# A change to a kernel

A Trainium2 kernel in raw Bass. Each change is traced through the code before it is run; then its result is given, and at the end why.

## The inputs

From the reference program:

~~~python
D_MODEL = 1024
BATCH = 1
SEQ = 256
DEPTH = 2
MLA_HEADS = 8
MLA_Q_LORA = 256
MLA_KV_LORA = 128
MLA_NOPE = 64
MLA_ROPE = 32
MLA_V = 64
MLA_WIDTH = MLA_HEADS * MLA_V
DIFF_HEADS = 4
DIFF_HEAD_DIM = 64
DIFF_WIDTH = DIFF_HEADS * 2 * DIFF_HEAD_DIM
DIFF_ROT = DIFF_HEAD_DIM // 4
ROPE_THETA = 500000.0
Q_BLOCK = 128
DEEPNORM_ALPHA = (2 * DEPTH) ** 0.25
DEEPNORM_BETA = (8 * DEPTH) ** -0.25
LN_EPS = 1e-5
RMS_EPS = 1e-6
IN_SPLITS = (MLA_Q_LORA, MLA_KV_LORA, MLA_ROPE, MLA_WIDTH,
             DIFF_WIDTH, DIFF_WIDTH, DIFF_WIDTH, DIFF_WIDTH, 2 * D_MODEL)
IN_COLS = sum(IN_SPLITS)
GRID_W = 64
CTX_LEN = 256
N_MIXERS = 2
N_HEADS = 16
N_KV_HEADS = 4
HEAD_DIM = 64
GROUP = N_HEADS // N_KV_HEADS
Q_WIDTH = N_HEADS * HEAD_DIM
KV_WIDTH = N_KV_HEADS * HEAD_DIM
WINDOW = 128
BLOCK = 128
SPAN = BLOCK + 2 * WINDOW
ROPE_BASE = 10000.0
AXIS_DIM = HEAD_DIM // 2
FOURIER_GROUPS = 4
FOURIER_GROUP_CH = D_MODEL // FOURIER_GROUPS
D_FF = 2816
N_MOD = 9
NEG_INF = -1e30
def setup_inputs(seed=0):
    out = dict(first_inputs(seed))
    for name, value in second_inputs(seed + 1).items():
        if name != "x":
            out[name + "_2"] = value
    return out
def setup_inputs(seed=0):
    import zlib
    import numpy as np
    out = dict(_drawn_inputs(seed))
    spreads = {}
    factors = {'g_q': 8.0,
     'w_q_up': 3.138,
     'g_kv': 8.0,
     'w_kv_up': 2.707,
     'diff_lambda': 3.002,
     'g_diff': 8.0,
     'w_branch_a': 2.687,
     'b_merge': 8.0,
     'mod_b_2': 4.091,
     'attn_bqkv_2': 8.0,
     'attn_sink_2': 8.0}
    for name, (base, spread) in spreads.items():
        noise = np.random.default_rng([zlib.crc32(name.encode()), seed]).standard_normal(out[name].shape)
        drawn = base * np.exp(spread * noise) if base else spread * noise
        out[name] = __import__('jax').numpy.asarray(drawn.astype(out[name].dtype))
    for name, factor in factors.items():
        out[name] = (out[name] * factor).astype(out[name].dtype)
    return out
~~~

## The kernel

This version passes the check below. Parts that the changes do not touch are left out, as marked.

~~~python
import math
from contextlib import ExitStack, contextmanager
import numpy as np
import concourse.bass as bass
from concourse import mybir
F32 = mybir.dt.float32
F32R = mybir.dt.float32r
ACT = mybir.ActivationFunctionType
ALU = mybir.AluOpType
AX = mybir.AxisListType
P = 128
TOK = 256
NT = TOK // P
D = 1024
KD = D // P
LAYERS = 2
Q_LORA, KV_LORA, ROPE = 256, 128, 32
HEADS, NOPE, DV = 8, 64, 64
QK = NOPE + ROPE
DHEADS, DD = 4, 64
DROT = DD // 4
LOW = Q_LORA + KV_LORA + ROPE
WIDE = 4608
GATE_A, Q_D, K_D, V_D, GATE_B, GATES = 0, 512, 1024, 1536, 2048, 2560
# ... lines 25 to 29 left out
AH, AKV, AD = 16, 4, 64
QKV = AH * AD + 2 * AKV * AD
# ... lines 32 to 39 left out
MOD_COLS = N_MOD * KD
MOD_CHUNKS = N_MOD * D // 512
CTX_CHUNKS = 5 * D // 512
# ... lines 43 to 49 left out
MOD_RING = 2
ACC = ["acc0", "acc1", "acc2", "acc3"]
TURN = ["turn0", "turn1"]
SCORE = ["score0", "score1"]
BANKS = ACC + TURN + SCORE
C_LAT, C_CTX, G_Q, G_KV, G_DIFF, N_SMALL = 0, KD, 2 * KD, 2 * KD + 4, 2 * KD + 6, 2 * KD + 8
class Counts:
    def __init__(self):
        self.value, self.steps = {}, {}
    def next(self, name, n=1):
        self.value[name] = self.value.get(name, 0) + n
        self.steps[name] = self.steps.get(name, 0) + n
        return self.value[name]
    def now(self, name):
        return self.value.get(name, 0)
    @contextmanager
    def loop(self, eng, times, per):
        before, steps = dict(self.value), dict(self.steps)
# ... lines 68 to 76 left out
def program(nc, a, out, blocks=2):
    with ExitStack() as ctx:
        scope = [ctx]
        def sb(name, shape, dt=F32):
            return scope[0].enter_context(nc.sbuf_tensor(name, shape, dt))
        def sem(name):
            return ctx.enter_context(nc.semaphore(name))
        bank = {b: ctx.enter_context(nc.psum_tensor(b, [P, 512], F32)) for b in BANKS}
        raw = sb("raw", [P, RAW_SLOTS, LOAD])
        w_hi = sb("w_hi", [P, SPLIT_SLOTS, PIECE], F32R)
        w_lo = sb("w_lo", [P, SPLIT_SLOTS, PIECE], F32R)
        x = sb("x", [P, NT, D])
# ... lines 89 to 96 stand in the diff
        ln_rows = sb("ln_rows", [P, 2, D])
        cols = sb("cols", [P, N_SMALL])
        modb = sb("modb", [P, LAYERS, MOD_COLS])
        mod_lat = sb("mod_lat", [P, LAYERS, MOD_COLS])
        mod_ctx = sb("mod_ctx", [P, MOD_COLS])
        silu_c = sb("silu_c", [P, 2 * KD])
        sink = sb("sink", [P, AH])
        neg_sink = sb("neg_sink", [P, AH])
        lam_const = sb("lam_const", [P, 2 * LAYERS])
# ... lines 106 to 112 stand in the diff
        inv_std = sb("inv_std", [P, NT, 2])
        mean_factor = sb("mean_factor", [P, 1])
        eps = sb("eps", [P, 1])
        turned = sb("turned", [P, 2, 512])
        squares = turned[:].rearrange("p s n -> p (s n)").bitcast(mybir.dt.bfloat16).rearrange("p (t n) -> p t n", t=NT)
# ... lines 118 to 125 left out
        wide = sb("wide", [P, NT, WIDE])
        work = sb("work", [P, 3072])
        v_a = sb("v_a", [P, NT, HEADS * DV])
# ... lines 129 to 138 left out
        row_inv = sb("row_inv", [P, HEADS, 4])
        diff_sq = sb("diff_sq", [P, DHEADS * NT])
# ... lines 141 to 144 left out
        probs = work[:, 0:2048].rearrange("p (s n) -> p s n", s=4)
        probsT = work[:, 2048:3072].rearrange("p (s k q) -> p s k q", s=2, k=NT)
        lam_rows = work[:, 0:LAYERS * 4 * DD]
        lam_prod = work[:, 512:512 + LAYERS * 2 * DD].rearrange("p (a d) -> p a d", d=DD)
        modb_rows = work[0:MOD_COLS, 1024:1024 + LAYERS * P].rearrange("p (l n) -> p l n", l=LAYERS)
        small_rows = work[0:N_SMALL, 1536:1536 + P]
# ... lines 151 to 167 left out
        qkv = sb("qkv", [P, NT, QKV])
# ... lines 169 to 177 left out
        att_inv = sb("att_inv", [P, AH, NT])
# ... lines 179 to 187 left out
        att_probs = att_work[:, 0:2048].rearrange("p (s t n) -> p s t n", s=2, t=NT)
        att_probsT = att_work[:, 2048:4096].rearrange("p (s t k q) -> p s t k q", s=2, t=NT, k=4)
        full = {b: sem(b + "_full") for b in BANKS}
        moved = {b: sem(b + "_moved") for b in BANKS}
# ... lines 192 to 199 left out
        small_in = sem("small_in")
# ... lines 201 to 203 left out
        mod_in = [sem(f"mod_in{s}") for s in range(MOD_RING)]
        mod_step = sem("mod_step")
        ctx_step = sem("ctx_step")
# ... lines 207 to 221 left out
        diff_sq_ready = sem("diff_sq_ready")
# ... lines 223 to 240 left out
        exps_ready = sem("exps_ready")
        block = ctx.enter_context(nc.Block())
        @block.sync
        def _(sp):
            c = Counts()
# ... lines 246 to 251 stand in the diff
                return (slot_at[0] - 1) % RAW_SLOTS
            def load(view, src):
                s = slot()
                dst = view(raw[:, s, :])
                half = dst.shape[1] // 2
                for rows in (slice(0, half), slice(half, 2 * half)):
                    sp.dma_start(dst[:, rows, :], src[:, rows, :]).then_inc(raw_in[s], 16)
# ... lines 259 to 287 left out
            def ffn(l, j):
                def up(at):
                    for k in (0, 4):
                        s = slot()
                        dst = raw[:, s, :].rearrange("p (k h n) -> p k h n", k=4, h=2)
                        for h in range(2):
                            sp.dma_start(dst[:, :, h, :], w_up[l, j, :, k:k + 4, h, at]).then_inc(raw_in[s], 16)
# ... lines 295 to 367 left out
        def _(pe):
# ... lines 369 to 374 left out
            def take(b):
                pe.wait_ge(moved[b], c.next(b))
                return bank[b]
            def landed(*names):
                for b in names:
                    pe.wait_ge(moved[b], c.now(b) + 1)
            def next_turn():
                turn_at[0] += 1
                return TURN[(turn_at[0] - 1) % 2]
# ... lines 384 to 387 left out
            def turn(src):
                after = []
                for g in range(4):
# ... lines 391 to 396 left out
                    m.then_inc(full[b], 1)
# ... lines 398 to 412 left out
                    m.then_inc(piece_done, 1)
            def mod_sum(ctx_too):
                pe.wait_ge(mod_step, c.next("mod", 8) + 2 * MOD_RING)
# ... lines 416 to 422 stand in the diff
            pe.wait_ge(small_in, 16 * 8)
            b = next_turn()
            dst = take(b)
            for l in range(LAYERS):
                m = nc.tensor.transpose(dst[:, l * MOD_COLS:(l + 1) * MOD_COLS], modb_rows[:, l, :],
                                        ident[0:MOD_COLS, 0:MOD_COLS])
            m.then_inc(full[b], 1)
            b = next_turn()
            m = nc.tensor.transpose(take(b)[:, 0:N_SMALL], small_rows, ident[0:N_SMALL, 0:N_SMALL])
            m.then_inc(full[b], 1)
            per = {"piece": 64, "x": 2, "turn0": 19, "turn1": 19, "acc0": 16, "acc1": 16, "acc2": 10, "acc3": 10,
                   "score0": 8, "score1": 17, "mod": 72, "low": 1, "q": 1, "k": 1, "rot": 1, "probs": DHEADS, "y": 1, "merged": 1}
            with c.loop(pe, LAYERS, per):
# ... lines 436 to 445 left out
                for tiles in (range(2), range(2, 3)):
# ... lines 447 to 452 left out
                    m.then_inc(full[b], 1)
# ... lines 454 to 471 left out
                def turn_heads(src, width, n):
                    for u in range(n):
# ... lines 474 to 479 left out
                        m.then_inc(full[b], 1)
# ... lines 481 to 488 left out
                def scores(h):
                    b = SCORE[h % 2]
                    dst = take(b)
                    for t in range(NT):
                        m = nc.tensor.matmul(dst[:, t * TOK:t * TOK + TOK], qkT[0:QK, h, t * P:t * P + P],
                                             qkT[0:QK, HEADS + h, :], start=True, stop=True)
                    m.then_inc(full[b], 1)
                def turn_probs(p):
                    b = next_turn()
                    dst = take(b)
                    for kt in range(NT):
                        for t in range(NT):
                            m = nc.tensor.transpose(dst[:, kt * TOK + t * P:kt * TOK + t * P + P],
                                                    p[:, t * TOK + kt * P:t * TOK + kt * P + P], ident[:])
                    m.then_inc(full[b], 1)
                    return b
                def values(h, turned_in, v, width):
                    landed(turned_in)
                    b = ACC[h % 2]
                    dst = take(b)
                    for t in range(NT):
                        for kt in range(NT):
                            m = nc.tensor.matmul(dst[:, t * width:(t + 1) * width], probsT[:, h % 2, kt, t * P:t * P + P],
# ... lines 512 to 523 stand in the diff
                        dst = take(b)
                        r = slice(m_ * DD, m_ * DD + DD)
                        for t in range(NT):
                            m = nc.tensor.matmul(dst[:, t * TOK:t * TOK + TOK], qkdT[r, h, t * P:t * P + P],
# ... lines 528 to 538 stand in the diff
                             else wide[:, t, GATE_B + (k - 4) * P:GATE_B + (k - 4) * P + P])
                for n in range(2):
                    project(ACC[0:2], 2, k0=0, after=after)
# ... lines 542 to 548 left out
            def gate_rows():
                pe.wait_ge(diag_ready, c.next("diag"))
                for n in range(2):
                    b = SCORE[n]
                    nc.tensor.matmul(take(b)[:], ones[:], gate_diag[:, 4 * n:4 * n + 4, :], start=True, stop=True).then_inc(full[b], 1)
            def ffn(src, mods):
                after = turn(lambda t, k: src[:, t, k * P:k * P + P])
                def turn_hidden(half):
# ... lines 557 to 563 left out
                    m.then_inc(full[b], 1)
# ... lines 565 to 590 left out
            def attention():
# ... lines 592 to 596 left out
                def pairs(src):
# ... lines 598 to 602 left out
                    m.then_inc(full[b], 1)
# ... lines 604 to 612 left out
                landed(*TURN)
                def scores(h):
                    r = slice(h % 2 * AD, h % 2 * AD + AD)
                    for t in range(NT):
# ... lines 617 to 634 stand in the diff
                    for t in range(NT):
                        for kt in range(4):
                            o = AKV * AD + g
                            v = qkv[:, kt, AH * AD + o:AH * AD + o + AD] if kt < 2 else ctx_kv[:, kt - 2, o:o + AD]
# ... lines 639 to 644 stand in the diff
                    project(ACC[2 * n:2 * n + 2], 4, after=after if n == 0 else None)
            def fourier():
                turn(lambda t, k: x[:, t, k * P:k * P + P])
                landed(*TURN)
                pe.wait_ge(dft_in, 32)
                for t in range(NT):
                    for g in range(FGROUPS):
# ... lines 652 to 655 left out
                        m.then_inc(full[b], 1)
# ... lines 657 to 659 left out
                for g in range(FGROUPS):
# ... lines 661 to 667 left out
                    m.then_inc(full[b], 1)
# ... lines 669 to 685 left out
        def _(act):
# ... lines 687 to 698 left out
            def filled(b):
                act.wait_ge(full[b], c.next(b))
                return bank[b]
# ... lines 702 to 706 left out
            def next_turn():
                turn_at[0] += 1
                return TURN[(turn_at[0] - 1) % 2]
# ... lines 710 to 714 left out
            def turn_by_feature(slot, scales):
                src = filled(next_turn())
                for i, (scale, shift) in enumerate(scales):
                    at = slice(i * TOK, i * TOK + TOK)
                    if shift is None:
                        m = nc.scalar.activation(turned[:, slot, at], src[:, at], ACT.Copy, scale=scale)
# ... lines 721 to 737 stand in the diff
            b = next_turn()
            step(nc.scalar.activation(cols[:], filled(b)[:, 0:N_SMALL], ACT.Copy))
            nc.scalar.activation(silu_c[:], cols[:, 0:2 * KD], ACT.Silu).then_inc(moved[b], 1)
            act.wait_ge(lam_ready, 1)
            nc.scalar.activation(lam_sum[:], lam_sum[:], ACT.Exp).then_inc(lam_exp, 1)
            def inverse_root(ready, name, value, done):
                act.wait_ge(ready, c.next(name))
                nc.scalar.activation(value, value, ACT.Sqrt).then_inc(done, 1)
            def norm_root(x=x):
                for t in range(NT):
                    act.wait_ge(mean_ready, c.next("mean"))
                    step(nc.scalar.activation(squares[:, t, :], x[:, t, :], ACT.Square, bias=neg_mean[:, t:t + 1],
                                              accum_out=square_sum[:, t:t + 1]))
# ... lines 751 to 755 left out
            with c.loop(act, LAYERS, per):
# ... lines 757 to 767 left out
                for t in range(NT):
                    nc.scalar.activation(work[:, t * 512:t * 512 + Q_LORA], low[:, t, 0:Q_LORA], ACT.Square,
                                         accum_out=low_sq[:, t:t + 1])
                    m = nc.scalar.activation(work[:, t * 512 + Q_LORA:t * 512 + 384], low[:, t, Q_LORA:Q_LORA + KV_LORA], ACT.Square,
                                             accum_out=low_sq[:, 2 + t:3 + t])
# ... lines 773 to 787 left out
                for half in range(2):
                    for t in range(NT):
# ... lines 790 to 792 left out
                        nc.scalar.activation(v_a[:, t, half * 256:half * 256 + 256].rearrange("p (h n) -> p h n", n=DV),
                                             kv[:, :, NOPE:NOPE + DV], ACT.Copy).then_inc(moved[b], 1)
# ... lines 795 to 798 left out
                nc.scalar.activation(wide[:, :, GATE_B:GATE_B + 512], wide[:, :, GATE_B:GATE_B + 512], ACT.Silu).then_inc(silu_ready, 1)
                nc.scalar.preload_act_table(ACT.Sigmoid)
                act.wait_ge(bias_added, c.next("bias"))
                nc.scalar.activation(wide[:, :, GATES:GATES + 2048], wide[:, :, GATES:GATES + 2048], ACT.Sigmoid).then_inc(gates_ready, 1)
                nc.scalar.preload_act_table(ACT.Exp)
                for u in range(12):
                    b = next_turn()
                    if u % 2 == 0:
                        dst, width = (qkT[0:QK, 2 * u:2 * u + 2, :], QK) if u < 8 else (qkdT[:, 2 * (u - 8):2 * (u - 8) + 2, :], P)
                        nc.scalar.activation(dst.rearrange("p h n -> p (h n)"), filled(b)[0:width, :], ACT.Copy).then_inc(moved[b], 1)
                    else:
                        c.next(b)
                def exps(b, p, rows, h, m_, scale):
                    for t in range(NT):
                        m = nc.scalar.activation(p[:, t * TOK:t * TOK + TOK], bank[b][:, t * TOK:t * TOK + TOK], ACT.Exp,
                                                 bias=neg_max[:, h, 2 * m_ + t:2 * m_ + t + 1], scale=scale,
                                                 accum_out=row_sum[:, h, 2 * m_ + t:2 * m_ + t + 1])
                    m.then_inc(moved[b], 1)
                for h in range(HEADS):
                    c.next(ACC[h % 2])
                    c.next(next_turn())
                    act.wait_ge(max_ready, c.next("max"))
                    exps(SCORE[h % 2], probs[:, h % 4, :], None, h, 0, MLA_SCALE)
                def diff_exps(h):
# ... lines 823 to 838 stand in the diff
                for g in range(2):
                    turn_by_feature(g, [(gains[:, 3:4], None)] * 2)
                split(8)
# ... lines 842 to 846 left out
            def gate_rows():
                for n in range(2):
                    nc.scalar.activation(gate_row[:, n * 512:n * 512 + 512], filled(SCORE[n])[:], ACT.Copy).then_inc(moved[SCORE[n]], 1)
            def turn_modulated(mod, j):
                act.wait_ge(moved["score1"], c.now("score1") + 1)
# ... lines 852 to 887 left out
            def attention():
# ... lines 889 to 901 left out
                def exps(h):
# ... lines 903 to 908 left out
                for h in range(AH):
                    if h + 1 < AH:
                        exps(h + 1)
                    for t in range(NT):
                        b = next_turn()
                        if t == 0:
                            nc.scalar.activation(att_probsT[:, h % 2, t, :, :].rearrange("p k q -> p (k q)"), filled(b)[:], ACT.Copy).then_inc(moved[b], 1)
# ... lines 916 to 923 left out
            def fourier():
                for g in range(4):
                    c.next(next_turn())
                for t in range(NT):
                    for g in range(FGROUPS):
                        b = ACC[g]
                        if g % 2 == 0:
                            nc.scalar.activation(spectrum[:, t, g, :], filled(b)[:], ACT.Copy).then_inc(moved[b], 1)
# ... lines 932 to 952 left out
        def _(dve):
            c = Counts()
            split_at, turn_at = [0], [0]
            nc.vector.memset(raw[:, 0:2, :].rearrange("p s (k n) -> p s k n", k=4)[:, :, :, LOW:512], 0.0).then_inc(piece_done, SPLIT_SLOTS)
            nc.vector.memset(ones[:], 1.0).then_inc(lo_ready, RAW_PIECES)
            for i, b in enumerate(BANKS):
# ... lines 959 to 964 stand in the diff
                for _ in range(n):
                    i = split_at[0]
                    split_at[0] += 1
# ... lines 968 to 973 left out
            def filled(b):
                dve.wait_ge(full[b], c.next(b))
                return bank[b]
            def products(n):
                dve.wait_ge(piece_done, c.next("piece", n) + SPLIT_SLOTS)
            def next_turn():
                turn_at[0] += 1
                return TURN[(turn_at[0] - 1) % 2]
# ... lines 982 to 1006 left out
            dve.wait_ge(small_in, 16 * 8)
# ... lines 1008 to 1023 left out
            def layer_norm(update, scratch, x=x, ready=x_ready, rows=32):
                for t in range(NT):
                    update(t)
                    nc.vector.scalar_tensor_tensor(out=neg_mean[:, t:t + 1], in0=x_sum[:, t, 0:1], scalar=x_sum[:, t, 1:2],
                                                   in1=mean_factor[:], op0=ALU.add, op1=ALU.mult).then_inc(mean_ready, 1)
                dve.wait_ge(ln_in, c.next("ln", rows))
                for t in range(NT):
# ... lines 1031 to 1035 left out
                    nc.vector.scalar_tensor_tensor(out=x[:, t, :], in0=scratch(t), scalar=inv_std[:, t, 1:2], in1=ln_rows[:, 1, :],
                                                   op0=ALU.mult, op1=ALU.add).then_inc(ready, 1)
            def mod_feature(k, ctx_too):
                s = k // 2 % MOD_RING
# ... lines 1040 to 1059 stand in the diff
                        done += 1
            def mod_store(l, at, ctx_too):
                src = filled("score1")
                if ctx_too:
                    nc.vector.tensor_tensor(mod_ctx[:, at], src[:, 4:8], modb[:, l, at], ALU.add)
                nc.vector.tensor_tensor(mod_lat[:, l, at], src[:, 0:4], modb[:, l, at], ALU.add).then_inc(moved["score1"], 1)
# ... lines 1066 to 1069 left out
            with c.loop(dve, LAYERS, per) as l:
# ... lines 1071 to 1077 left out
                nc.vector.tensor_scalar(low_inv[:, 2:4], low_sq[:, 2:4], 1.0 / KV_LORA, RMS_EPS, ALU.mult, ALU.add).then_inc(low_var, 1)
# ... lines 1079 to 1082 left out
                step(nc.vector.reciprocal(low_inv[:], low_inv[:]))
                for t in range(NT):
                    nc.vector.tensor_scalar(low[:, t, 0:Q_LORA], low[:, t, 0:Q_LORA], low_inv[:, t:t + 1], None, ALU.mult)
# ... lines 1086 to 1096 stand in the diff
                dve.wait_ge(moved["acc3"], c.next("acc3 moved", 6) + 1)
                for t in range(NT):
                    m = rotate(q_a[:, t, :].rearrange("p (h n) -> p h n", n=QK)[:, :, NOPE:QK], HEADS,
# ... lines 1100 to 1118 left out
                for u in range(12):
                    b = next_turn()
                    if u % 2:
                        dst, width = (qkT[0:QK, 2 * u:2 * u + 2, :], QK) if u < 8 else (qkdT[:, 2 * (u - 8):2 * (u - 8) + 2, :], P)
                        nc.vector.tensor_copy(dst.rearrange("p h n -> p (h n)"), filled(b)[0:width, :]).then_inc(moved[b], 1)
# ... lines 1124 to 1126 left out
                def maxima(h, banks, scale):
# ... lines 1128 to 1131 left out
                    step(m)
                    n = 2 * len(banks)
                    nc.vector.tensor_scalar(neg_max[:, h, 0:n], row_max[:, h, 0:n], -scale, None, ALU.mult).then_inc(max_ready, 1)
# ... lines 1135 to 1140 stand in the diff
                    if h + 1 < HEADS:
                        maxima(h + 1, [SCORE[(h + 1) % 2]], MLA_SCALE)
# ... lines 1143 to 1153 stand in the diff
                    if h + 1 < DHEADS:
                        maxima(h + 1, SCORE, DIFF_SCALE)
                    for b in SCORE:
# ... lines 1157 to 1160 left out
                    for t in range(NT):
                        m = nc.vector.tensor_scalar(p0[:, t, :], p0[:, t, :], row_inv[:, h, t:t + 1], None, ALU.mult)
                    step(m)
                    for t in range(NT):
                        m = nc.vector.scalar_tensor_tensor(out=p0[:, t, :], in0=p1[:, t, :], scalar=row_inv[:, h, 2 + t:3 + t],
# ... lines 1166 to 1177 stand in the diff
                for h in range(DHEADS):
                    for t in range(NT):
                        y = wide[:, t, GATE_B + h * P:GATE_B + h * P + P]
                        m = nc.vector.tensor_scalar(y, y, diff_inv[:, NT * h + t:NT * h + t + 1], None, ALU.mult)
# ... lines 1182 to 1188 left out
                for n in range(2):
                    split_and_mod(4)
                    products(4)
                    for i, b in enumerate(ACC):
                        gate = wide[:, i % 2, GATES + i // 2 * D + n * 512:GATES + i // 2 * D + n * 512 + 512]
                        nc.vector.tensor_tensor(gate, bank[b][:], gate, ALU.mult).then_inc(moved[b], 1)
                    dve.wait_ge(moved["acc3"], c.next("acc3 moved", 2 if n == 0 else 1) + 1)
                    for t in range(NT):
                        g1 = wide[:, t, GATES + n * 512:GATES + n * 512 + 512]
                        m = nc.vector.tensor_tensor(g1, g1, wide[:, t, GATES + D + n * 512:GATES + D + n * 512 + 512], ALU.add)
                    if n == 0:
                        mod_store(0, bass.ds(l * 16 + 4 * CTX_CHUNKS, 4), False)
# ... lines 1201 to 1209 stand in the diff
                    for n in range(2):
                        xs = x[:, t, n * 512:n * 512 + 512]
                        b = ACC[2 * n + t]
                        nc.vector.scalar_tensor_tensor(out=xs, in0=xs, scalar=DEEPNORM, in1=bank[b][:], op0=ALU.mult, op1=ALU.add,
                                                       accum_out=x_sum[:, t, n:n + 1]).then_inc(moved[b], 1)
# ... lines 1215 to 1220 left out
            def gate_rows(mod, j, factor):
                dve.wait_ge(moved["score1"], c.now("score1") + 1)
# ... lines 1223 to 1229 left out
            def post_norm(x, ready, rows=32):
                dve.wait_ge(moved["score1"], c.now("gate"))
                def update(t):
                    halves = [slice(0, 512), slice(512, D)]
                    for n, at in enumerate(halves):
                        b = ACC[2 * n + t]
                        nc.vector.tensor_tensor(gated[:, t, at], bank[b][:], gate_row[:, at], ALU.mult).then_inc(moved[b], 1)
# ... lines 1237 to 1287 left out
            def attention():
# ... lines 1289 to 1297 left out
                for b in ACC[0:2]:
                    dve.wait_ge(moved[b], c.now(b + " moved") + 1)
# ... lines 1300 to 1304 left out
                for n in range(3):
                    split(4)
                    products(4)
                    for t in range(NT):
                        b = ACC[(2 if n % 2 == 0 else 0) + t]
                        nc.vector.tensor_tensor(qkv[:, t, n * 512:n * 512 + 512], bank[b][:], qkv_bias[:, n * 512:n * 512 + 512], ALU.add).then_inc(moved[b], 1)
                acc_uses(1, 2)
                for b in ACC:
                    dve.wait_ge(moved[b], c.now(b + " moved") + 1)
# ... lines 1314 to 1334 left out
                for u in range(8):
                    b = next_turn()
                    if u % 2:
                        dst = kT[:, 2:4, TOK:] if u < 2 else qT[:, 2 * (u - 2):2 * (u - 2) + 2, :] if u < 6 else kT[:, 2:4, 0:TOK]
                        nc.vector.tensor_copy(dst, filled(b)[:].rearrange("p (h n) -> p h n", h=2)).then_inc(moved[b], 1)
                    else:
                        c.next(b)
                def maxima(h):
                    for t in range(NT):
                        b = SCORE[t]
                        nc.vector.tensor_tensor_reduce(out=att_probs[:, h % 2, t, :], in0=filled(b)[:], in1=band[:, t, :], scale=1.0,
# ... lines 1346 to 1351 stand in the diff
                        maxima(h + 1)
                    dve.wait_ge(exps_ready, c.next("exps"))
                    step(nc.vector.tensor_tensor(att_inv[:, h, :], att_sum[:, h, :], sink_exp[:, h, :], ALU.add))
                    step(nc.vector.reciprocal(att_inv[:, h, :], att_inv[:, h, :]))
                    for t in range(NT):
                        b = next_turn()
                        if t:
# ... lines 1359 to 1369 stand in the diff
                products(8)
                post_norm(x, x_ready)
            def fourier():
                lat = mod_lat[:, 1, :]
                dve.wait_ge(moved["score1"], c.now("score1") + 1)
# ... lines 1375 to 1383 left out
                for t in range(NT):
                    for g in range(FGROUPS):
                        b = ACC[g]
                        if g % 2:
                            nc.vector.tensor_copy(spectrum[:, t, g, :], filled(b)[:]).then_inc(moved[b], 1)
# ... lines 1389 to 1409 left out
def shape_constants():
    at = np.arange(TOK)
# ... lines 1412 to 1442 left out
~~~

## The check

Each version is built for the chip and then run in the instruction-level simulator with its race detector on. The run must end, and the outputs must be finite and agree with the reference within bounds. A version can fail by a data race, a semaphore race, a deadlock, NaN or inf, wrong values, a read of memory that it has not written, or a refusal by the build. The simulator fills memory that was never written with NaN and refuses most reads of bytes that still belong to an earlier tile.

## Change 1, to the kernel above

~~~diff
--- before.py
+++ after.py
@@ -89,8 +89,8 @@
         xT_hi = sb("xT_hi", [P, KD, TOK], F32R)
         xT_lo = sb("xT_lo", [P, KD, TOK], F32R)
         mod_raw = sb("mod_raw", [P, MOD_RING, 2, 512])
-        acc_lat = sb("acc_lat", [P, 512])
-        acc_ctx = sb("acc_ctx", [P, 512])
+        acc_lat = sb("acc_lat", [P, 2, 512])
+        acc_ctx = sb("acc_ctx", [P, 2, 512])
         ident = sb("ident", [P, P])
         ones = sb("ones", [P, P])
         tables = sb("tables", [P, NT, 2 * ROPE + 2 * DROT + 2 * AD])
@@ -106,7 +106,7 @@
         neg_lam = sb("neg_lam", [P, LAYERS])
         diff_gain = sb("diff_gain", [P, LAYERS])
         gains = sb("gains", [P, 4])
-        free = sb("free", [P, len(BANKS) + 2])
+        free = sb("free", [P, len(BANKS) + 3])
         neg_mean = sb("neg_mean", [P, NT])
         x_sum = sb("x_sum", [P, NT, 2])
         square_sum = sb("square_sum", [P, NT])
@@ -246,6 +246,17 @@
             slot_at = [0]
             sp.dma_start(x[:], a["x"][0].rearrange("(t p) d -> p t d", p=P)).then_inc(x_in, 16)
             sp.dma_start(ident[:], a["ident"]).then_inc(x_in, 16)
+            sp.dma_start(lam_rows, a["diff_lambda"].rearrange("l a d -> (l a d)").partition_broadcast(P)).then_inc(small_in, 16)
+            sp.dma_start(sink[:], a["attn_sink_2"][0].partition_broadcast(P)).then_inc(small_in, 16)
+            for at, n, src in (
+                (C_LAT, KD, a["c_2"].rearrange("a (k p) -> (a k) p", p=P)),
+                (C_CTX, KD, a["c_ctx_2"].rearrange("(k p) -> k p", p=P)),
+                (G_Q, 4, a["g_q"].rearrange("l (k p) -> (l k) p", p=P)),
+                (G_KV, 2, a["g_kv"]),
+                (G_DIFF, 2, a["g_diff"]),
+            ):
+                sp.dma_start(small_rows[at:at + n, :], src).then_inc(small_in, 16)
+            sp.dma_start(modb_rows, a["mod_b_2"].rearrange("l (v p) -> v l p", p=P)).then_inc(small_in, 16)
             def slot():
                 slot_at[0] += 1
                 sp.wait_ge(lo_ready, 2 * c.next("load"))
@@ -416,7 +427,7 @@
                 dst = take("score1")
                 for i, acc in enumerate((acc_lat, acc_ctx) if ctx_too else (acc_lat,)):
                     for j in range(4):
-                        m = nc.tensor.matmul(dst[:, 4 * i + j:4 * i + j + 1], acc[:, j * P:j * P + P], ones[:, 0:1],
+                        m = nc.tensor.matmul(dst[:, 4 * i + j:4 * i + j + 1], acc[:, 1, j * P:j * P + P], ones[:, 0:1],
                                              start=True, stop=True)
                 m.then_inc(full["score1"], 1)
             pe.wait_ge(x_in, 32)
@@ -512,12 +523,16 @@
                                                  v(kt), start=kt == 0, stop=kt == NT - 1)
                     m.then_inc(full[b], 1)
                 scores(0)
+                turned_in = {}
+                head_values = lambda h: values(h, turned_in[h], lambda kt: v_a[:, kt, h * DV:h * DV + DV], DV)
                 for h in range(HEADS):
                     ready = c.now(SCORE[h % 2]) + 1
                     if h + 1 < HEADS:
                         scores(h + 1)
                     pe.wait_ge(moved[SCORE[h % 2]], ready)
-                    values(h, turn_probs(probs[:, h % 4, :]), lambda kt: v_a[:, kt, h * DV:h * DV + DV], DV)
+                    turned_in[h] = turn_probs(probs[:, h % 4, :])
+                    if h:
+                        head_values(h - 1)
                 def diff_scores(h):
                     for m_ in range(2):
                         b = SCORE[m_]
@@ -528,11 +543,16 @@
                                                  qkdT[r, DHEADS + h, :], start=True, stop=True)
                         m.then_inc(full[b], 1)
                 diff_scores(0)
+                head_values(HEADS - 1)
+                diff_values = lambda h: values(h, turned_in[h], lambda kt: wide[:, kt, V_D + h * P:V_D + h * P + P], P)
                 for h in range(DHEADS):
                     if h + 1 < DHEADS:
                         diff_scores(h + 1)
                     pe.wait_ge(diff_probs, c.next("probs"))
-                    values(h, turn_probs(probs[:, h % 2 * 2, :]), lambda kt: wide[:, kt, V_D + h * P:V_D + h * P + P], P)
+                    turned_in[h] = turn_probs(probs[:, h % 2 * 2, :])
+                    if h:
+                        diff_values(h - 1)
+                diff_values(DHEADS - 1)
                 landed(*ACC[0:2])
                 pe.wait_ge(y_ready, c.next("y"))
                 after = turn(lambda t, k: wide[:, t, GATE_A + k * P:GATE_A + k * P + P] if k < 4
@@ -617,18 +637,7 @@
                         b = SCORE[t]
                         nc.tensor.matmul(take(b)[:], qT[r, h // 2, t * P:t * P + P], kT[r, h // (AH // AKV), :],
                                          start=True, stop=True).then_inc(full[b], 1)
-                scores(0)
-                for h in range(AH):
-                    if h + 1 < AH:
-                        scores(h + 1)
-                    pe.wait_ge(exps_ready, c.next("exps"))
-                    for t in range(NT):
-                        b = next_turn()
-                        dst = take(b)
-                        for kt in range(4):
-                            m = nc.tensor.transpose(dst[:, kt * P:kt * P + P], att_probs[:, h % 2, t, kt * P:kt * P + P], ident[:])
-                        m.then_inc(full[b], 1)
-                    landed(*TURN)
+                def values(h):
                     b = ACC[h % 2]
                     dst = take(b)
                     g = h // (AH // AKV) * AD
@@ -639,6 +648,21 @@
                             m = nc.tensor.matmul(dst[:, t * AD:t * AD + AD], att_probsT[:, h % 2, t, kt, :], v,
                                                  start=kt == 0, stop=kt == 3)
                     m.then_inc(full[b], 1)
+                scores(0)
+                for h in range(AH):
+                    if h + 1 < AH:
+                        scores(h + 1)
+                    pe.wait_ge(exps_ready, c.next("exps"))
+                    for t in range(NT):
+                        b = next_turn()
+                        dst = take(b)
+                        for kt in range(4):
+                            m = nc.tensor.transpose(dst[:, kt * P:kt * P + P], att_probs[:, h % 2, t, kt * P:kt * P + P], ident[:])
+                        m.then_inc(full[b], 1)
+                    if h:
+                        values(h - 1)
+                landed(*TURN)
+                values(AH - 1)
                 landed(*ACC[0:2])
                 after = turn(lambda t, k: qkv[:, t, k * P:k * P + P])
                 for n in range(2):
@@ -721,17 +745,6 @@
                     else:
                         m = nc.scalar.activation(turned[:, slot, at], src[:, at], ACT.Identity, bias=shift, scale=scale)
                 m.then_inc(turn_scaled, 1)
-            act.dma_start(lam_rows, a["diff_lambda"].rearrange("l a d -> (l a d)").partition_broadcast(P)).then_inc(small_in, 16)
-            act.dma_start(sink[:], a["attn_sink_2"][0].partition_broadcast(P)).then_inc(small_in, 16)
-            for at, n, src in (
-                (C_LAT, KD, a["c_2"].rearrange("a (k p) -> (a k) p", p=P)),
-                (C_CTX, KD, a["c_ctx_2"].rearrange("(k p) -> k p", p=P)),
-                (G_Q, 4, a["g_q"].rearrange("l (k p) -> (l k) p", p=P)),
-                (G_KV, 2, a["g_kv"]),
-                (G_DIFF, 2, a["g_diff"]),
-            ):
-                act.dma_start(small_rows[at:at + n, :], src).then_inc(small_in, 16)
-            act.dma_start(modb_rows, a["mod_b_2"].rearrange("l (v p) -> v l p", p=P)).then_inc(small_in, 16)
             b = next_turn()
             nc.scalar.activation(modb[:].rearrange("p l v -> p (l v)"), filled(b)[:, 0:LAYERS * MOD_COLS],
                                  ACT.Copy).then_inc(moved[b], 1)
@@ -823,16 +836,20 @@
                     act.wait_ge(max_ready, c.next("max"))
                     for m_ in range(2):
                         exps(SCORE[m_], probs[:, h % 2 * 2 + m_, :], None, h, m_, DIFF_SCALE)
+                def diff_squares(h):
+                    src = filled(ACC[h % 2])
+                    for t in range(NT):
+                        m = nc.scalar.activation(turned[:, h % 2, t * P:t * P + P], src[:, t * P:t * P + P], ACT.Square,
+                                                 accum_out=diff_sq[:, NT * h + t:NT * h + t + 1])
+                    m.then_inc(diff_sq_ready, 1)
                 diff_exps(0)
                 for h in range(DHEADS):
                     if h + 1 < DHEADS:
                         diff_exps(h + 1)
                     c.next(next_turn())
-                    src = filled(ACC[h % 2])
-                    for t in range(NT):
-                        m = nc.scalar.activation(turned[:, h % 2, t * P:t * P + P], src[:, t * P:t * P + P], ACT.Square,
-                                                 accum_out=diff_sq[:, NT * h + t:NT * h + t + 1])
-                    m.then_inc(diff_sq_ready, 1)
+                    if h:
+                        diff_squares(h - 1)
+                diff_squares(DHEADS - 1)
                 nc.scalar.preload_act_table(ACT.Sqrt)
                 inverse_root(diff_var, "diff_var", diff_inv[:], diff_std)
                 turn_plain(xT_hi, range(2))
@@ -959,6 +976,7 @@
                 nc.vector.memset(free[:, i:i + 1], 0.0).then_inc(moved[b], 1)
             nc.vector.memset(free[:, len(BANKS):len(BANKS) + 1], 0.0).then_inc(x_ready, 2)
             nc.vector.memset(free[:, len(BANKS) + 1:len(BANKS) + 2], 0.0).then_inc(mod_step, 2 * MOD_RING)
+            nc.vector.memset(free[:, len(BANKS) + 2:len(BANKS) + 3], 0.0).then_inc(ctx_step, 1)
             nc.vector.memset(eps[:], LN_EPS)
             nc.vector.memset(mean_factor[:], -1.0 / D)
             def split(n=1):
@@ -1040,20 +1058,22 @@
                 if k % 2 == 0:
                     dve.wait_ge(mod_in[s], 16 * c.next(f"mod_in{s}"))
                 w = mod_raw[:, s, k % 2, :]
-                for acc, done, name, at, free_at in ((acc_ctx, ctx_step, "mod_ctx", C_CTX, 0), (acc_lat, mod_step, "mod", C_LAT, 2 * MOD_RING)):
+                for acc, done, name, at, free_at in ((acc_ctx, ctx_step, "mod_ctx", C_CTX, 1), (acc_lat, mod_step, "mod", C_LAT, 2 * MOD_RING)):
                     if acc is acc_ctx and not ctx_too:
                         continue
                     by = silu_c[:, at + k:at + k + 1]
+                    dve.wait_ge(done, c.now(name) + free_at)
                     if k == 0:
-                        m = nc.vector.tensor_scalar(acc[:], w, by, None, ALU.mult)
+                        m = nc.vector.tensor_scalar(acc[:, 0, :], w, by, None, ALU.mult)
                     else:
-                        dve.wait_ge(done, c.now(name) + free_at)
-                        m = nc.vector.scalar_tensor_tensor(out=acc[:], in0=w, scalar=by, in1=acc[:], op0=ALU.mult, op1=ALU.add)
+                        m = nc.vector.scalar_tensor_tensor(out=acc[:, 1 if k == KD - 1 else 0, :], in0=w, scalar=by, in1=acc[:, 0, :], op0=ALU.mult, op1=ALU.add)
                     c.next(name)
                     m.then_inc(done, 1)
-            def split_and_mod(n, ctx_too=False):
+            def split_and_mod(n, ctx_too=False, store=None):
                 done = 0
                 for i in range(n):
+                    if store and i == n // 2:
+                        mod_store(*store)
                     split()
                     while done < (i + 1) * KD // n:
                         mod_feature(done, ctx_too)
@@ -1086,11 +1106,10 @@
                     m = nc.vector.tensor_scalar(low[:, t, Q_LORA:Q_LORA + KV_LORA], low[:, t, Q_LORA:Q_LORA + KV_LORA],
                                                 low_inv[:, 2 + t:3 + t], None, ALU.mult)
                 m.then_inc(low_ready, 1)
-                mod_store(0, bass.ds(l * 20, 4), True)
                 per = {"split": 8, "mod": 8, "mod_ctx": 8, "mod_in0": 2, "mod_in1": 2, "score1": 1}
                 with c.loop(dve, 4, per) as it:
-                    split_and_mod(8, True)
-                    mod_store(0, bass.ds(l * 20 + it * 4 + 4, 4), True)
+                    split_and_mod(8, True, (0, bass.ds(l * 20 + it * 4, 4), True))
+                mod_store(0, bass.ds(l * 20 + 16, 4), True)
                 turn_scaled_group(0, cT_hi[:, 0:2, :].rearrange("p k n -> p (k n)"), cT_lo[:, 0:2, :].rearrange("p k n -> p (k n)"))
                 turn_scaled_group(1, cT_hi[:, 2, :], cT_lo[:, 2, :])
                 split(8)
@@ -1135,6 +1154,13 @@
                 def move_probs(h):
                     b = next_turn()
                     nc.vector.tensor_copy(probsT[:, h % 2, :, :].rearrange("p k q -> p (k q)"), filled(b)[:]).then_inc(moved[b], 1)
+                def gate_values(h):
+                    src = filled(ACC[h % 2])
+                    for t in range(NT):
+                        gate = wide[:, t, GATE_A + h * DV:GATE_A + h * DV + DV]
+                        m = nc.vector.scalar_tensor_tensor(out=gate, in0=src[:, t * DV:t * DV + DV], scalar=row_inv[:, h, t:t + 1],
+                                                           in1=gate, op0=ALU.mult, op1=ALU.mult)
+                    m.then_inc(moved[ACC[h % 2]], 1)
                 maxima(0, SCORE[0:1], MLA_SCALE)
                 dve.wait_ge(silu_ready, c.next("silu"))
                 for h in range(HEADS):
@@ -1143,11 +1169,15 @@
                     dve.wait_ge(moved[SCORE[h % 2]], scored[SCORE[h % 2], h])
                     step(nc.vector.reciprocal(row_inv[:, h, 0:NT], row_sum[:, h, 0:NT]))
                     move_probs(h)
+                    if h:
+                        gate_values(h - 1)
+                gate_values(HEADS - 1)
+                def gate_diff_values(h):
+                    dve.wait_ge(diff_sq_ready, c.next("diff_sq"))
                     src = filled(ACC[h % 2])
                     for t in range(NT):
-                        gate = wide[:, t, GATE_A + h * DV:GATE_A + h * DV + DV]
-                        m = nc.vector.scalar_tensor_tensor(out=gate, in0=src[:, t * DV:t * DV + DV], scalar=row_inv[:, h, t:t + 1],
-                                                           in1=gate, op0=ALU.mult, op1=ALU.mult)
+                        gate = wide[:, t, GATE_B + h * P:GATE_B + h * P + P]
+                        m = nc.vector.tensor_tensor(gate, src[:, t * P:t * P + P], gate, ALU.mult)
                     m.then_inc(moved[ACC[h % 2]], 1)
                 maxima(0, SCORE, DIFF_SCALE)
                 for h in range(DHEADS):
@@ -1166,12 +1196,9 @@
                                                            in1=p0[:, t, :], op0=ALU.mult, op1=ALU.add)
                     m.then_inc(diff_probs, 1)
                     move_probs(h)
-                    dve.wait_ge(diff_sq_ready, c.next("diff_sq"))
-                    src = filled(ACC[h % 2])
-                    for t in range(NT):
-                        gate = wide[:, t, GATE_B + h * P:GATE_B + h * P + P]
-                        m = nc.vector.tensor_tensor(gate, src[:, t * P:t * P + P], gate, ALU.mult)
-                    m.then_inc(moved[ACC[h % 2]], 1)
+                    if h:
+                        gate_diff_values(h - 1)
+                gate_diff_values(DHEADS - 1)
                 nc.vector.tensor_scalar(diff_inv[:], diff_sq[:], 1.0 / (2 * DD), DIFF_EPS, ALU.mult, ALU.add).then_inc(diff_var, 1)
                 dve.wait_ge(diff_std, c.next("diff_std"))
                 step(nc.vector.reciprocal(diff_inv[:], diff_inv[:]))
@@ -1201,9 +1228,10 @@
                 m.then_inc(merged_ready, 1)
                 mod_store(0, bass.ds(l * 16 + 4 * CTX_CHUNKS + 4, 4), False)
                 turn_plain(xT_hi, xT_lo)
-                for n in range(2):
-                    split_and_mod(4)
-                    mod_store(0, bass.ds(l * 16 + 4 * CTX_CHUNKS + 8 + 4 * n, 4), False)
+                at = lambda n: (0, bass.ds(l * 16 + 4 * CTX_CHUNKS + 8 + 4 * n, 4), False)
+                split_and_mod(4)
+                split_and_mod(4, store=at(0))
+                mod_store(*at(1))
                 products(8)
                 c.next("acc2 moved", 9)
                 def update(t):
@@ -1346,6 +1374,12 @@
                                                        scalar=-3.0e38, op0=ALU.add, op1=ALU.max, accum_out=att_max[:, h, t:t + 1]).then_inc(moved[b], 1)
                     dve.wait_ge(moved[SCORE[1]], c.now(SCORE[1]) + 1)
                     nc.vector.tensor_scalar(att_neg[:, h, :], att_max[:, h, :], -ATT_SCALE, neg_sink[:, h:h + 1], ALU.mult, ALU.min).then_inc(max_ready, 1)
+                def scale_values(h):
+                    b = ACC[h % 2]
+                    src = filled(b)
+                    for t in range(NT):
+                        m = nc.vector.tensor_scalar(qkv[:, t, h * AD:h * AD + AD], src[:, t * AD:t * AD + AD], att_inv[:, h, t:t + 1], None, ALU.mult)
+                    m.then_inc(moved[b], 1)
                 maxima(0)
                 for h in range(AH):
                     if h + 1 < AH:
@@ -1359,11 +1393,9 @@
                             nc.vector.tensor_copy(att_probsT[:, h % 2, t, :, :].rearrange("p k q -> p (k q)"), filled(b)[:]).then_inc(moved[b], 1)
                         else:
                             c.next(b)
-                    b = ACC[h % 2]
-                    src = filled(b)
-                    for t in range(NT):
-                        m = nc.vector.tensor_scalar(qkv[:, t, h * AD:h * AD + AD], src[:, t * AD:t * AD + AD], att_inv[:, h, t:t + 1], None, ALU.mult)
-                    m.then_inc(moved[b], 1)
+                    if h:
+                        scale_values(h - 1)
+                scale_values(AH - 1)
                 acc_uses(AH // 2, 0)
                 turn_plain(xT_hi, xT_lo)
                 split(8)
~~~

### Trace

1. Inventory, in diff order.
- `acc_lat` and `acc_ctx` become `[P, 2, 512]`; `free` gains a column.
- Eight small DMAs on `small_in` move from `act` to `sp`.
- PE `mod_sum` reads `acc[:, 1, ...]`.
- PE MLA and differential `values` run one head late: TURN, ACC, `probsT`.
- PE attention `values` also runs one head late, with `landed(*TURN)` only after the loop.
- ACT `diff_squares` runs one head late.
- DVE: `ctx_step` is seeded with 1, `mod_feature` waits at every k, `split_and_mod` takes a `store`, and the context stores and last lat stores shift.
- DVE `gate_values`, `gate_diff_values` and `scale_values` run one head late.

2. Space. Each accumulator grows by 2048 B per partition, plus 4 B for `free`: 4100 B. `RAW_SLOTS`, `LOAD`, `PIECE` and many tensors are left out, so no total can be formed. Some risk remains open here.

3. Small loads. Do the readers still get everything? The moved DMAs are lam, sink, five rows and modb: 8. PE and DVE wait `small_in, 16 * 8` = 128, the full total, so no partial completion can satisfy them. The destinations are views of `work`, plus `sink`; nothing printed writes them earlier. The names are made before the block. A plain load from SP is an ordinary hardware-queue DMA.

4. `ctx_step`. The memset of `free[:, 10:11]` fits in 11 columns and gives 1. First chunk, k=0: wait `0 + 1`, met. k=1: wait 2, after k=0's increment. In the 4-trip loop `mod_ctx` is in `per`, so the count advances by 8 per trip. For lat, k=0 waits `now + 4`, met by the memset of 2 * MOD_RING. All increments come from DVE in the order of the waits. The new wait at k=0 also orders the write of `acc[:, 0]` after the former k=7 read of it.

5. Does k=7 overwrite `acc[:, 1]` while PE still sums the previous chunk? With n=8, features 0 to 3 run in i=0..3, `mod_store` runs at i=4, and feature 7 at i=7. The store does `filled("score1")`, which waits for the PE sum that read `acc[:, 1]`. With n=4 the store is at i=2, after features 0 to 3 and before 7. Feature 0 touches only half 0, which PE never reads. For split calls without `store`: the merge calls have stores between them, the chunk at +8 follows the store at +4, and the next layer follows `mod_store(*at(1))`. PE waits only on `mod_step`; ctx feature 7 is issued earlier in the strict-FIFO DVE queue than lat feature 7, as in the unmodified order.

6. Store indices. Context used to store l*20, then l*20+4+4*it. Now it=0 stores l*20, it=3 stores l*20+12, and the tail stores +16: the same five, in the same order. Lat: 40+l*16 and +4 are unchanged, then +8 in the middle of the second call, then +12. `score1` fills are consumed in PE order, one per trip.

7. Can the late store block PE? PE's sum n waits for store n-1, reached midway through DVE trip n. Of PE, DVE needs only sum n-1 and freed split slots to get there. Formerly DVE stored n-1 before splitting any piece of n, so sum n-1 cannot need pieces of n. Sum n needs feature 7 of n, later than the store anyway. The exact PE placement is left out, but this argument fixes it enough.

8. MLA on PE. h=0: scores(1), transposes(0) into a TURN bank. h=1: scores(2), transposes(1) into the other, then values(0). `landed(turned_in[0])` uses `c.now(b) + 1`; the last use of that bank is head 0, since head 2 takes it next. Exact. h=7: values(6); then `diff_scores(0)`, whose banks are released by exps 6 and 7, then values(7).

9. `probsT[:, h % 2]`: DVE `move_probs(h)` must follow values(h-2). At trip h-1 DVE ran `gate_values(h - 2)`, whose `filled(ACC[...])` waits for it. At h=2, gate_values(0) ran in trip 1. `probs` slots: exps(h+1) reuses the slot of h-3, and gate_values(h-2) in DVE trip h-1 precedes maxima(h+1), so those transposes are finished. The banks `ACC[0:2]` alternate and PE's `take` waits for the gate: 4 uses each, matching ACT's skipped counts.

10. Crossing into differential heads: `maxima(0, SCORE)` comes after gate_values(7), hence after every MLA transpose. Slots 0 to 3 are free, and `row_inv` of head 7 has been used in DVE order.

11. Differential heads, trip h=1: PE scores(2), transposes(1), values(0); ACT exps(2), then squares(0); DVE maxima(2), probabilities, `move_probs(1)`, then `gate_diff_values(0)`. Is there a cycle? ACT exps(2) needs maxima(2), which needs scores(2), which needs exps(1), already issued in trip 0. squares(0) needs values(0), which needs move_probs(0). None waits on the gate of head 0. exps(h+2) overwrites the slots of h: its maxima follow `move_probs(h)`, which waited for transposes(h). The gate waits `diff_sq_ready` before DVE reads the bank, so ACT and DVE do not collide there. After the loop, head 3 is squared, then gated, before `diff_inv` reads `diff_sq`.

12. Attention: values(h-1) has no `landed`. Does anything order it after the copies of h-1? Two turns per head put t=0 and t=1 always in the same bank parity. Each `take(b)` for head h waits `moved[b]` of head h-1, one by ACT and one by DVE. Both precede values(h-1). Head 15 has the explicit `landed(*TURN)`.

13. Reuse of `att_probsT[:, h % 2]`: ACT's copy(h) waits transposes(h), issued after values(h-2) on PE, and matmuls complete in program order. DVE's copy(h) also follows scale_values(h-2). `att_probs`: DVE maxima(h+1) overwrites h-1, but trip h-1's t=1 copy waited for the last transpose of h-1. `scale_values` writes columns 0..1023 of `qkv`; V starts at 1280, so a pending values reads nothing changed. Reads use `att_inv[:, h]`, kept per head. Totals for `acc_uses` stay 8 for each of `ACC[0:2]`.

14. Operands: the moved vector operations take one PSUM tensor each, with SBUF for the rest; accumulators are SBUF fp32 and the PE slice is 128 columns. The local name `at` is bound to a lambda, and printed helpers bind their own `at`.

15. Weighing: no printed line gives a fault. The riskiest new access is attention's values(h-1) without its own wait, closed by `take(b)` for both TURN banks. Next is `acc[:, 1]`, closed by the store before k=7. What remains is the unformed space sum and the omitted lines. The forecast is a pass.

Verdict before the run: it passes the check (chance of passing: 87 in 100).

### Result

The version passed the check.

## Why change 1 passed

A near version failed with a data race:

~~~text
RaceCondition: Single-core race (core 0)
WRITE(acc_ctx) without proper synchronization with prior op READ(acc_ctx) which is DVE instruction #98, but this WRITE is only synchronized with DVE instructions through #96.
[cut]
~~~

From that version to this one:

~~~diff
--- before.py
+++ after.py
@@ -107,5 +107,5 @@
         diff_gain = sb("diff_gain", [P, LAYERS])
         gains = sb("gains", [P, 4])
-        free = sb("free", [P, len(BANKS) + 2])
+        free = sb("free", [P, len(BANKS) + 3])
         neg_mean = sb("neg_mean", [P, NT])
         x_sum = sb("x_sum", [P, NT, 2])
@@ -977,4 +977,5 @@
             nc.vector.memset(free[:, len(BANKS):len(BANKS) + 1], 0.0).then_inc(x_ready, 2)
             nc.vector.memset(free[:, len(BANKS) + 1:len(BANKS) + 2], 0.0).then_inc(mod_step, 2 * MOD_RING)
+            nc.vector.memset(free[:, len(BANKS) + 2:len(BANKS) + 3], 0.0).then_inc(ctx_step, 1)
             nc.vector.memset(eps[:], LN_EPS)
             nc.vector.memset(mean_factor[:], -1.0 / D)
@@ -1058,12 +1059,12 @@
                     dve.wait_ge(mod_in[s], 16 * c.next(f"mod_in{s}"))
                 w = mod_raw[:, s, k % 2, :]
-                for acc, done, name, at, free_at in ((acc_ctx, ctx_step, "mod_ctx", C_CTX, 0), (acc_lat, mod_step, "mod", C_LAT, 2 * MOD_RING)):
+                for acc, done, name, at, free_at in ((acc_ctx, ctx_step, "mod_ctx", C_CTX, 1), (acc_lat, mod_step, "mod", C_LAT, 2 * MOD_RING)):
                     if acc is acc_ctx and not ctx_too:
                         continue
                     by = silu_c[:, at + k:at + k + 1]
+                    dve.wait_ge(done, c.now(name) + free_at)
                     if k == 0:
                         m = nc.vector.tensor_scalar(acc[:, 0, :], w, by, None, ALU.mult)
                     else:
-                        dve.wait_ge(done, c.now(name) + free_at)
                         m = nc.vector.scalar_tensor_tensor(out=acc[:, 1 if k == KD - 1 else 0, :], in0=w, scalar=by, in1=acc[:, 0, :], op0=ALU.mult, op1=ALU.add)
                     c.next(name)
~~~

The weak place is half 0 of the accumulators at a chunk boundary. Feature 7 reads `in1=acc[:, 0, :]` while writing half 1; the next chunk's feature 0 then overwrites `acc[:, 0, :]`, both on the Vector engine. The skill's Vector page says its DRAIN is no data-visibility fence, and the checker likewise demands a wait. Before the change, `mod_store` stood between chunks: its `filled("score1")` waited for the PE sum, itself behind feature 7. Now the store comes halfway through the next chunk, after feature 0.

`dve.wait_ge(done, c.now(name) + free_at)`, moved above `if k == 0`, restores the order. For the context, eight counted features plus the seed of 1 make the wait 9, which needs feature 7's increment.

The near version waited only under `else`. Its message names a WRITE of `acc_ctx` unsynchronised with READ #98 and ordered only through #96. Features 1 to 7 each waited for every earlier feature, so the one unguarded write is feature 0, against the previous feature 7. Whether the seed is needed, or only the hoisted wait, is not run separately; 8 + 0 would also demand all eight increments.

Half 1, which PE reads, is protected separately: the middle store waits for PE's sum before feature 7 writes it.

On a chip. No chip run of this version is shown, and a pass in the simulator leaves that open.

The trace in hindsight. The forecast was right. Step 4 decided it: the new wait at k=0 orders the write of `acc[:, 0]` after feature 7's read; step 5 covered half 1, with the store at i=4 of 8 or i=2 of 4. Recounted and holding: 4100 B, eight loads for 128, context stores at 0 to 16 past `l*20`, four uses by the head values for each of `ACC[0:2]` in MLA and eight in attention, V at column 1280. Step 2 could form no space total; the pass settles that doubt. Step 7 inferred PE's placement of the sums from the former order, with those lines left out; the run shows no deadlock. Step 15 ranked attention's late values first, though the near version broke at the boundary of step 4.

To carry over. When a store that waited on another engine is moved past the next chunk's first write to an accumulator, check that a wait or an explicit drain still orders this first write after the last same-engine read of those bytes, even on the Vector queue.
